# A change to a kernel

A Trainium2 kernel in raw Bass. Each change is traced through the code before it is run; then its result is given, and at the end why.

## The inputs

From the reference program:

~~~python
D_MODEL = 1024
BATCH = 1
SEQ = 512
DEPTH = 1
DEC_BATCH = 8
DEC_SEQ = 1
PAST_LEN = 4096
PAGE_SIZE = 128
RET_HEADS = 4
RET_DK = 128
RET_DV = 128
RET_WIDTH = RET_HEADS * RET_DV
SSD_HEADS = 8
SSD_HEAD_DIM = 64
SSD_WIDTH = SSD_HEADS * SSD_HEAD_DIM
SSD_GROUPS = 2
SSD_STATE = 128
CONV_WIDTH = 4
CONV_CH = SSD_WIDTH + 2 * SSD_GROUPS * SSD_STATE
MIX_WIDTH = RET_WIDTH + SSD_WIDTH
CHUNK = 128
MEM_TOKENS = 256
X_HEADS = 4
X_HEAD_DIM = D_MODEL // X_HEADS
D_FF = 2816
ROPE_BASE = 10000.0
EPS = 1e-6
Q_END = RET_HEADS * RET_DK
K_END = Q_END + RET_HEADS * RET_DK
V_END = K_END + RET_WIDTH
G_END = V_END + RET_WIDTH
Z_END = G_END + SSD_WIDTH
XBC_END = Z_END + CONV_CH
IN_PROJ_WIDTH = XBC_END + SSD_HEADS
kernel_name = 'hymba_retnet_ssd_macaron_memxattn_step'
~~~

The reference program's inputs, by name, type and shape:

~~~text
x_prompt: float32 [1, 512, 1024]
x_sample: float32 [8, 1, 1024]
mem_prompt: float32 [1, 256, 1024]
state_ret: float32 [1, 8, 4, 128, 128]
state_ssm: float32 [1, 8, 8, 64, 128]
state_conv: float32 [1, 8, 3, 1024]
cache_mem_k: float32 [1, 8, 256, 4, 256]
cache_mem_v: float32 [1, 8, 256, 4, 256]
ffn1_norm: float32 [1, 1024]
ffn1_w1: float32 [1, 1024, 2816]
ffn1_w3: float32 [1, 1024, 2816]
ffn1_w2: float32 [1, 2816, 1024]
mix_norm: float32 [1, 1024]
w_in: float32 [1, 1024, 3592]
ret_gn_gain: float32 [1, 512]
conv_w: float32 [1, 4, 1024]
conv_b: float32 [1, 1024]
dt_bias: float32 [1, 8]
A_log: float32 [1, 8]
D_skip: float32 [1, 8]
ssd_norm: float32 [1, 512]
w_out: float32 [1, 1024, 1024]
x_norm: float32 [1, 1024]
mem_norm: float32 [1, 1024]
w_xq: float32 [1, 1024, 1024]
w_xk: float32 [1, 1024, 1024]
w_xv: float32 [1, 1024, 1024]
w_xo: float32 [1, 1024, 1024]
ffn2_norm: float32 [1, 1024]
ffn2_w1: float32 [1, 1024, 2816]
ffn2_w3: float32 [1, 1024, 2816]
ffn2_w2: float32 [1, 2816, 1024]
final_norm: float32 [1024]
~~~

## The kernel

This version passes the check below. Parts that the changes do not touch are left out, as marked.

~~~python
from contextlib import ExitStack
import numpy as np
import concourse.bass as bass
from concourse import mybir
F32 = mybir.dt.float32
F32R = mybir.dt.float32r
ALU = mybir.AluOpType
ACT = mybir.ActivationFunctionType
AX_X = mybir.AxisListType.X
P = 128
D = 1024
DT = D // P
SEQ = 512
NS = 8
T = NS + SEQ
HT = T // 2
BANK = 512
# ... lines 18 to 21 left out
HS = 8
HP = 64
SG = 2
CH = 128
# ... lines 26 to 56 left out
SPLIT_LIST = [("ffn1", 8), ("mix", 8), ("mem", 8), ("ret", 4), ("ssd", 4), ("x", 8), ("ffn2", 8)]
# ... lines 58 to 60 left out
        self.name, self.units, self.cols, self.u0, self.freed = name, units, cols, u0, freed
# ... lines 62 to 64 left out
    for name, units, cols, tiles in STAGE_LIST:
# ... lines 66 to 74 left out
STAGES, UNITS = make_stages()
# ... lines 76 to 80 left out
SPLIT0 = starts(SPLIT_LIST, 0)
SPLIT_TILES = dict(SPLIT_LIST)
MADE0 = starts(MADE_LIST, 0)
def tables():
# ... lines 85 to 103 left out
    square = np.concatenate([eye, np.ones((P, P)), small], 1)
# ... lines 105 to 109 left out
def build(nc, A, PLAN=("ffn1", "mix", "xattn", "ffn2")):
    ctx = ExitStack()
    with ctx:
        def sb(name, shape, dt=F32, stack=ctx):
            return stack.enter_context(nc.sbuf_tensor(name, shape, dt))
        def sem(name):
            return ctx.enter_context(nc.semaphore(name))
        ps = ctx.enter_context(nc.psum_tensor("ps", [P, 8 * BANK], F32))
        def bank(b, n=BANK, at=0, rows=P, row0=0):
            return ps[row0:row0 + rows, b * BANK + at:b * BANK + at + n]
        def half(b, x):
            return ps[:, (b + x) * BANK:(b + x) * BANK + HT]
        def tile_halves(b):
            return ps[:, b * BANK:(b + 2) * BANK].rearrange("p (a c) -> p a c", a=2)[:, :, 0:HT]
        def two(ap):
            return ap.rearrange("p (a c) -> p a c", a=2)
# ... lines 126 to 128 left out
        x_hi = sb("x_hi", [P, DT, T], F32R)
        x_lo = sb("x_lo", [P, DT, T], F32R)
# ... lines 131 to 133 left out
        gains = sb("gains", [P, 6 * DT + HR + HR])
        square = sb("square", [P, 2 * P + 8])
        xf = sb("xf", [P, 2, T])
        sq = sb("sq", [P, 2, T])
        sq_sum = sb("sq_sum", [P, T])
# ... lines 139 to 141 left out
        ident, ones = (square[:, i * P:(i + 1) * P] for i in range(2))
        inv_d, inv_512, inv_p, eps = (square[:, 2 * P + i:2 * P + i + 1] for i in range(4))
# ... lines 144 to 150 left out
        mix = ExitStack()
# ... lines 152 to 164 left out
        cx, qx_a, oa_hi = region("cx", HT4, [("cx", [P, 4, T])], [("qx_a", [P, 4, T])], [("oa_hi", [P, 4, T])])
        cb, ssd_hi, qx_b, ob_hi = region("cb", HT4, [("cb", [P, 4, T])], [("ssd_hi", [P, 4, T])],
# ... lines 167 to 205 left out
        wdt_hi = sb("wdt_hi", [P, DT * HS], F32R, mix)
        wdt_lo = sb("wdt_lo", [P, DT * HS], F32R, mix)
# ... lines 208 to 226 left out
        y_rows = cb[0:NS, 0, NS:T]
        q_mask, c_mask = cb[:, 1, NS:NS + HR * NS * NS], cb[:, 1, NS + HR * NS * NS:NS + (HR + SG) * NS * NS]
        gn_inv, gn_inv_s = cb[0:HR, 2, NS:T], cb[0:HR, 3, NS:2 * NS]
        c_smp = cb[:, 3, 2 * NS:2 * NS + NS * NS + HR * HR]
        own_column, pick_mean = c_smp[:, 0:NS * NS], c_smp[:, NS * NS:NS * NS + HR * HR]
        pick_h = flat(x_hi)[0:HR, DT * MEM:DT * MEM + HR * P].rearrange("p (h c) -> p h c", h=HR)
        inv_hi, inv_lo = (flat(t)[0:HR, DT * MEM + HR * P:DT * MEM + HR * P + T] for t in (x_hi, x_lo))
# ... lines 234 to 240 stand in the diff
        w_lo = sem("w_lo")
        unit_done = sem("unit_done")
# ... lines 243 to 245 left out
        sq_done = sem("sq_done")
        sq_added = sem("sq_added")
# ... lines 248 to 255 left out
        x_lo_done = sem("x_lo_done")
# ... lines 257 to 259 left out
        def unit_hi(v, j, cols):
            nc.scalar.wait_ge(w_loaded[j % RAW], w_load_count(v, j))
            nc.scalar.wait_ge(unit_done, v - RING + 1)
            nc.scalar.activation(w_hi_t[j][:, 0:cols], w_raw[j % RAW][:, 0:cols], ACT.Copy).then_inc(w_hi, 1)
# ... lines 264 to 281 left out
        def split_first(v):
            nc.scalar.wait_ge(w_loaded[v % RAW], 16 * (v // RAW + 1))
            nc.scalar.activation(w_hi_t[v][:, 0:UNIT_COLS[v]], w_raw[v % RAW][:, 0:UNIT_COLS[v]],
                                 ACT.Copy).then_inc(w_hi, 1)
        def turns(eng, stage, body):
            first = 1 if stage.u0 == 0 else 0
            if stage.loops > 2:
                if first:
                    body(0)
                with eng.Fori(first, stage.loops - 1) as i:
                    body(i)
                body(stage.loops - 1)
            else:
                for i in range(stage.loops):
                    body(i)
        def three(out, w_h, w_l, m_h, m_l, start, stop):
# ... lines 298 to 304 stand in the diff
                if ready:
                    nc.tensor.wait_ge(ready[0], ready[1] + k0 + kk + 1)
                w_h, w_l = (w[slot][:, kk * P:(kk + 1) * P] for w in (w_hi_t, w_lo_t))
                m_h, m_l = operand(k0 + kk)
                s, e = first and kk == 0, last and kk == blocks - 1
# ... lines 310 to 319 stand in the diff
                    b = 2 * (tile % 2)
                    first, last = j % per_tile == 0, j % per_tile == per_tile - 1
                    nc.tensor.wait_ge(w_lo, u + 1)
                    if first:
# ... lines 324 to 357 stand in the diff
                return [(t * P, P, t * P) for t in range(MT)]
            return [(NS + c * CH, CH, c * CH) for c in range(NCH)] + [(0, NS, SEQ)]
        def norm_rows_pe(name, inv_n):
            w, r = NORM_COLS[name], NORM_AT[name]
            nc.tensor.wait_ge(sq_added, SQ0[name] + NORM_TILES[name] + 1)
            for t, (c0, _, _) in enumerate(row_tiles(w)):
                mm = nc.tensor.matmul(bank(6, 1, t), sq_sum[:, c0:c0 + P], inv_n, start=True, stop=True)
            mm.then_inc(rows_done, 1)
# ... lines 366 to 381 left out
        def norm_spread_pe(name):
            nc.tensor.wait_ge(diag_done, NORM_AT[name] + 1)
            for t, (_, n, to) in enumerate(row_tiles(NORM_COLS[name])):
                mm = nc.tensor.matmul(ps[:, 4 * BANK + to:4 * BANK + to + n], ones, diag[:, t, 0:n],
                                      start=True, stop=True)
            mm.then_inc(spread_done, 1)
        def norm_rstd_act(name):
# ... lines 389 to 393 left out
            nc.scalar.activation(rstd[:, lead:w], ps[:, 4 * BANK:4 * BANK + w - lead], ACT.Copy).then_inc(rstd_done, 1)
        def gained_hi(name, k, source, dest):
            nc.scalar.activation(dest, source, ACT.Copy, scale=gain(name, k)).then_inc(x_hi_done, 1)
        def gained_lo(name, k, source, hi, dest, count):
            nc.vector.wait_ge(x_hi_done, count)
            nc.vector.scalar_tensor_tensor(out=dest, in0=source, scalar=gain(name, k), in1=f32(hi), op0=ALU.mult,
                                           op1=ALU.subtract).then_inc(x_lo_done, 1)
        def made_hi_act(name, dest):
            for k in range(SPLIT_TILES[name]):
                nc.scalar.wait_ge(xf_done, MADE0[name] + k + 1)
                nc.scalar.activation(dest(k), xf[:, k % 2, :], ACT.Copy).then_inc(x_hi_done, 1)
        def made_dve(name, make, dest_hi, dest_lo):
            s0, n = SPLIT0[name], SPLIT_TILES[name]
            for k in range(n + 1):
                if k < n:
                    nc.vector.wait_ge(x_lo_done, s0 + k - 1)
                    make(k, xf[:, k % 2, :]).then_inc(xf_done, 1)
                if k:
                    nc.vector.wait_ge(x_hi_done, s0 + k)
                    nc.vector.tensor_tensor(dest_lo(k - 1), xf[:, (k - 1) % 2, :], f32(dest_hi(k - 1)),
                                            ALU.subtract).then_inc(x_lo_done, 1)
        def normed(name, source, w=T):
            def make(k, out):
                return nc.vector.scalar_tensor_tensor(out=out, in0=source(k), scalar=gain(name, k),
                                                      in1=rstd[:, 0:w], op0=ALU.mult, op1=ALU.mult)
# ... lines 419 to 426 stand in the diff
        def norm_of_h_dve(name):
            norm_diag_dve(name)
            nc.vector.wait_ge(rstd_done, NORM_AT[name] + 1)
        def h_tile_act(name, n, i=None):
            k = n if i is None else i * 2 + n
            norm_square(name, n, h[:, k, :], i)
            if isinstance(k, int):
                nc.scalar.activation(x_hi[:, k, :], h[:, k, :], ACT.Copy, scale=gain(name, k)).then_inc(x_hi_done, 1)
            else:
                nc.scalar.activation(x_hi[:, k, :], h[:, k, :], ACT.Copy,
                                     scale=gains[:, bass.ds(k + GAIN0[name], 1)]).then_inc(x_hi_done, 1)
        def h_tile_dve(name, n, i=None):
            k = n if i is None else i * 2 + n
            g = gain(name, k) if isinstance(k, int) else gains[:, bass.ds(k + GAIN0[name], 1)]
            nc.vector.wait_ge(x_hi_done, k + (SPLIT0[name] + 1))
            nc.vector.scalar_tensor_tensor(out=x_lo[:, k, :], in0=h[:, k, :], scalar=g, in1=f32(x_hi[:, k, :]),
                                           op0=ALU.mult, op1=ALU.subtract).then_inc(x_lo_done, 1)
            norm_add(name, n, i)
# ... lines 445 to 451 stand in the diff
            norm_of_h_act(norm)
            def up_turn(i):
                for j in range(RING):
                    jj = j // 2
                    if j % 2 == 0:
                        ahead(unit_hi, up, i, j)
                        nc.scalar.wait_ge(pair_free[0], i * 2 + (up.freed + jj + 1))
                        nc.scalar.activation(sq[:, 0, :], sq[:, 0, :], ACT.Silu).then_inc(silu_done, 1)
                    else:
                        ahead(unit_hi, up, i, j)
                        nc.scalar.wait_ge(gu_done, i * 2 + (f * FT + jj + 1))
                        nc.scalar.activation(gu_hi[:, i * 2 + jj, :], xf[:, jj, :], ACT.Copy).then_inc(gu_hi_done, 1)
# ... lines 464 to 474 left out
        def ffn_dve(up, down, norm, next_norm, f):
            up, down = STAGES[up], STAGES[down]
            norm_of_h_dve(norm)
            def up_turn(i):
                for j in range(RING):
                    ahead(unit_lo, up, i, j)
                    jj, product = j // 2, xf[:, j // 2, :]
                    nc.vector.wait_ge(unit_done, i * RING + (up.u0 + j + 1))
# ... lines 483 to 490 left out
                    nc.vector.wait_ge(pair_free[1], i * 2 + (up.freed + jj + 1))
                    nc.vector.wait_ge(silu_done, i * 2 + (f * FT + jj + 1))
                    nc.vector.tensor_tensor(product, product, sq[:, 0, :], ALU.mult).then_inc(gu_done, 1)
# ... lines 494 to 496 left out
            def down_turn(i):
                for j in range(RING):
                    ahead(unit_lo, down, i, j)
                    if j % 2:
                        tile = h[:, i * 2 + j // 2, :]
                        nc.vector.wait_ge(unit_done, i * RING + (down.u0 + j + 1))
# ... lines 503 to 507 left out
            norm_clear()
# ... lines 509 to 512 left out
        dt_w_lo = sem("dt_w_lo")
        dve_step = sem("dve_step")
        act_step = sem("act_step")
# ... lines 516 to 521 stand in the diff
        dt_one = sem("dt_one")
        dt_log = sem("dt_log")
# ... lines 524 to 526 left out
        xc_done = sem("xc_done")
        conv_s_sum = sem("conv_s_sum")
# ... lines 529 to 559 left out
        W_QK, W_V, W_XBC, W_GZ = (STAGES[n] for n in ("qk", "v", "xbc", "gz"))
        W_XK, W_XV, W_OUT = (STAGES[n] for n in ("xk", "xv", "out"))
        class Own:
            def __init__(self, eng, s):
                self.eng, self.sem, self.n = eng, s, 0
            def do(self, ins):
                self.n += 1
                ins.then_inc(self.sem, 1)
                self.eng.wait_ge(self.sem, self.n)
        own_v, own_a, own_p = Own(nc.vector, dve_step), Own(nc.scalar, act_step), Own(nc.gpsimd, pool_step)
        def v4(ap, n=HR):
            return ap.rearrange("p (h c) -> p h c", h=n)
        def qk_dve():
            nc.vector.wait_ge(mix_loaded, 96)
            for a in range(2):
                ins = nc.vector.tensor_tensor(rope[:, a, :], rope[:, a, :], rstd[:, :], ALU.mult)
            own_v.do(ins)
            for j in range(8):
# ... lines 578 to 580 left out
                nc.vector.wait_ge(unit_done, W_QK.u0 + j + 1)
                if j:
                    nc.vector.wait_ge(rot_done, j)
                for lo, hi in ((0, 64), (64, 0)):
                    src = ps[hi:hi + 64, b * BANK:(b + 2) * BANK].rearrange("p (a c) -> p a c", a=2)[:, :, 0:HT]
                    nc.vector.tensor_tensor(two(xf[lo:lo + 64, 0, :]), src, two(rope[hi:hi + 64, 1, :]), ALU.mult)
                nc.vector.tensor_tensor(two(xf[:, 1, :]), tile_halves(b), two(rope[:, 0, :]),
                                        ALU.mult).then_inc(pair_free[pr], 1)
                nc.vector.wait_ge(pair_free[pr], W_QK.freed + j // 2 + 1)
                nc.vector.tensor_tensor(out, xf[:, 0, :], xf[:, 1, :], ALU.add).then_inc(rot_done, 1)
        def qk_act():
            for j in range(8):
                ahead(unit_hi, W_QK, j // RING, j % RING)
# ... lines 594 to 599 stand in the diff
                nc.tensor.wait_ge(w_lo, W_V.u0 + j + 1)
                for t in range(TOKT):
                    for kk in range(2):
                        k = 2 * j + kk
                        x_h, x_l = x_hi[:, k, token_cols(t)], x_lo[:, k, token_cols(t)]
# ... lines 605 to 616 stand in the diff
            nc.scalar.activation(wdt_hi[:, :], wdt[:, :], ACT.Copy).then_inc(dt_w_hi, 1)
# ... lines 618 to 623 stand in the diff
                if t % 2:
                    ins.then_inc(pair_free[t // 2], 1)
            nc.scalar.activation(vs[:, :], bank(4, rows=NS), ACT.Copy,
# ... lines 627 to 631 left out
        def v_dve():
            nc.vector.wait_ge(dt_w_hi, 1)
            nc.vector.tensor_tensor(wdt_lo[:, :], wdt[:, :], f32(wdt_hi[:, :]), ALU.subtract).then_inc(dt_w_lo, 1)
            for j in range(4):
                ahead(unit_lo, W_V, 0, j)
            do = own_v.do
# ... lines 638 to 673 left out
        def ret_b_pe(c):
# ... lines 675 to 678 left out
            for i in range(HR):
                cut = slice(i * P, (i + 1) * P)
# ... lines 681 to 684 left out
            for i in range(HR):
                cut = slice(i * P, (i + 1) * P)
# ... lines 687 to 698 left out
        def ret_b_dve(c):
# ... lines 700 to 704 left out
            for i in range(HR):
                cut = slice(i * P, (i + 1) * P)
                ins = nc.vector.scalar_tensor_tensor(out=ret_s[:, c % 2, cut], in0=ret_s[:, (c - 1) % 2, cut],
                                                     scalar=CDEC[i], in1=bank(7, P, i * P), op0=ALU.mult, op1=ALU.add)
            ins.then_inc(ret_s_done, 1)
        def ret_b_act(c):
            nc.scalar.wait_ge(ret_b, c + 1)
            nc.scalar.activation(q_t[:, :, chunk(c)], v4(bank(6)), ACT.Copy).then_inc(ret_y, 1)
        def xbc_pe():
            def after(j):
                (ret_b_pe if j % 2 else ret_a_pe)(j // 2)
            gemm(W_XBC, x_tiles, x_lo_done, SPLIT0["mix"], after=after)
        def xbc_act():
            nc.scalar.wait_ge(pads_clear, 1)
            def silu(n):
                nc.scalar.wait_ge(conv_done, n + 1)
                nc.scalar.activation(conv_tile(n)[:, NS:T], sq[:, n % 2, 0:SEQ], ACT.Silu).then_inc(xc_done, 1)
            for j in range(8):
                ahead(unit_hi, W_XBC, j // RING, j % RING)
                if j:
                    silu(j - 1)
# ... lines 726 to 737 stand in the diff
            for j in range(8):
                ahead(unit_lo, W_XBC, j // RING, j % RING)
                acc = sq[:, j % 2, 0:SEQ]
                b, pr, lead = 2 * (j % 2), j % 2, TAPS - 1
                nc.vector.wait_ge(unit_done, W_XBC.u0 + j + 1)
                if j >= 2:
                    nc.vector.wait_ge(last_kept, j - 1)
                nc.vector.tensor_tensor(conv_in[:, j % 2, lead:lead + HT - NS], ps[:, b * BANK + NS:b * BANK + HT],
# ... lines 746 to 751 left out
                if j >= 2:
                    nc.vector.wait_ge(xc_done, j - 1)
                do(nc.vector.tensor_scalar(acc, conv_in[:, j % 2, 0:SEQ], conv_w[:, 0, j:j + 1],
                                           conv_b[:, j:j + 1], ALU.mult, ALU.add))
                for t in range(1, TAPS):
                    ins = nc.vector.scalar_tensor_tensor(out=acc, in0=conv_in[:, j % 2, t:t + SEQ],
                                                         scalar=conv_w[:, t, j:j + 1], in1=acc,
                                                         op0=ALU.mult, op1=ALU.add)
                    if t < TAPS - 1:
                        do(ins)
                ins.then_inc(conv_done, 1)
                nc.vector.tensor_copy(conv_last[:, j, :], conv_in[:, j % 2, SEQ:SEQ + TAPS - 1]).then_inc(last_kept, 1)
                if j % 2 == 0:
# ... lines 765 to 770 stand in the diff
                                       conv_s[:, :, :].rearrange("p t (n b) -> p (t n) b", b=NS),
                                       small[:, 0:TAPS * 8].unsqueeze(2).to_broadcast([P, TAPS * 8, NS]), ALU.mult))
            do(nc.vector.tensor_reduce(total, taps.rearrange("p (t x) -> p x t", t=TAPS), AX_X, ALU.add))
# ... lines 774 to 779 stand in the diff
            nc.tensor.matmul(bank(4, NCH * HS), upper, a_dt[:, 0:NCH * HS], start=True, stop=True)
            nc.tensor.matmul(bank(4, NCH * HS, NCH * HS), ones, a_dt[:, 0:NCH * HS],
# ... lines 782 to 789 left out
        def cum_act():
            nc.scalar.wait_ge(cum_diff, 1)
            nc.scalar.activation(decay[:, :, :], decay[:, :, :], ACT.Exp).then_inc(decay_done, 1)
        def ssd_a_pe(c):
            if c == 0:
                nc.tensor.wait_ge(xc_done, 9)
                nc.tensor.wait_ge(cum_diff, 1)
                nc.tensor.wait_ge(ret_y, NCH)
                nc.tensor.wait_ge(ret_s_done, NCH)
            else:
                nc.tensor.wait_ge(ssd_y, c)
# ... lines 801 to 804 left out
            for i in range(4):
                nc.tensor.transpose(bank(4, P, i * P), cx[:, i, chunk(c)], ident)
# ... lines 807 to 814 left out
        def ssd_b_pe(c):
# ... lines 816 to 821 left out
            for i in range(HS):
                out = bank(4, CH, (i // 2) * CH, rows=HP, row0=HP * (i % 2))
                cut, wide = slice(i * HP, (i + 1) * HP), slice(i * CH, (i + 1) * CH)
# ... lines 825 to 831 left out
        def ssd_a_dve(c):
# ... lines 833 to 840 left out
            for i in range(HS):
                ins = nc.vector.scalar_tensor_tensor(out=ssd_l[:, i * CH:(i + 1) * CH],
# ... lines 843 to 847 left out
            for g in range(SG):
                w = v4(ssd_l[:, g * 4 * CH:(g + 1) * 4 * CH], 4)
                ins = nc.vector.tensor_tensor(w, bank(5, CH, (SG + g) * CH).unsqueeze(1).to_broadcast([P, 4, CH]), w,
                                              ALU.mult)
            ins.then_inc(ssd_w_done, 1)
        def ssd_b_dve(c):
            nc.vector.wait_ge(ssd_b, c + 1)
            for i in range(4):
                ins = nc.vector.scalar_tensor_tensor(out=cx[:, i, chunk(c)], in0=cx[:, i, chunk(c)],
# ... lines 857 to 864 left out
        def ssd_a_act(c):
# ... lines 866 to 869 left out
            nc.scalar.activation(b_tok[:, :], bank(5, SG * P), ACT.Copy).then_inc(b_tok_done, 1)
            nc.scalar.wait_ge(lmat_raw, c + 1)
            nc.scalar.activation(ssd_l[:, :], ssd_l[:, :], ACT.Exp).then_inc(lmat_done, 1)
        def ssd_pool(c):
            heads = slice(c * HS, (c + 1) * HS)
            nc.gpsimd.wait_ge(ea_done, c + 1)
            for g in range(SG):
                e = v4(ssd_e[:, g * 4 * CH:(g + 1) * 4 * CH], 4)
                ins = nc.gpsimd.tensor_tensor(e, e, cb[:, SG + g, chunk(c)].unsqueeze(1).to_broadcast([P, 4, CH]),
# ... lines 879 to 893 left out
        def au_pool(c):
# ... lines 895 to 901 stand in the diff
                                    a_dt[:, c * HS:(c + 1) * HS].unsqueeze(2).to_broadcast([P, HS, CH]),
                                    ALU.mult).then_inc(au_done, 1)
        def gz_pe():
            cum_pe()
            def after(j):
                (ssd_b_pe if j % 2 else ssd_a_pe)(j // 2)
            gemm(W_GZ, x_tiles, x_lo_done, SPLIT0["mix"], after=after)
        def gz_act():
            cum_act()
            for j in range(8):
                ahead(unit_hi, W_GZ, j // RING, j % RING)
# ... lines 913 to 918 stand in the diff
                    mem_square(j - 1)
                    mem_square(j)
        def gz_dve():
            cum_dve()
            norm_clear()
            for j in range(8):
                ahead(unit_lo, W_GZ, j // RING, j % RING)
                out = g_t[:, j, :] if j < 4 else z_t[:, j - 4, :]
# ... lines 927 to 932 stand in the diff
                    norm_add("mem", j - 1)
                    norm_add("mem", j)
                    ssd_b_dve(j // 2)
        def mem_square(n):
            if n == 0:
                nc.scalar.wait_ge(mem_loaded, 16)
            norm_square("mem", n, mem_t[:, n, :])
# ... lines 940 to 1024 left out
        def masks_dve():
# ... lines 1026 to 1029 left out
            for out, source, n in ((q_mask, q_t[:, :, 0:NS], HR), (c_mask, cb[:, SG:2 * SG, 0:NS], SG)):
                ins = nc.vector.tensor_tensor(out.rearrange("p (h a b) -> p h a b", h=n, a=NS),
# ... lines 1032 to 1083 left out
        def sm_r_dve():
            nc.vector.wait_ge(y_back, 2)
            for i in range(4):
                ins = nc.vector.scalar_tensor_tensor(out=cx[:, i, 0:NS], in0=cx[:, i, 0:NS], scalar=d_skip[:, i:i + 1],
# ... lines 1088 to 1169 left out
        def gn_gate_dve(i):
            nc.vector.wait_ge(gn_squared, i + 1)
            for k, c in ((i, slice(NS, T)),) if i < HR else [(k, slice(0, NS)) for k in range(HR)]:
                ins = nc.vector.scalar_tensor_tensor(out=q_t[:, k, c], in0=q_t[:, k, c], scalar=gain("ret", k),
# ... lines 1174 to 1198 left out
        def gn_spread_pe(i):
# ... lines 1200 to 1205 left out
            for a in range(2):
                cols = slice(a * HT, (a + 1) * HT)
# ... lines 1208 to 1245 left out
        def gated_add_dve(n):
            nc.vector.wait_ge(sq_done, SQD0["ssd"] + n + 1)
            nc.vector.wait_ge(sq_added, SQ0["ssd"] + n + 1)
            if n < 4:
                ins = nc.vector.tensor_tensor(sq_sum[:, NS:T], sq_sum[:, NS:T], sq[:, n % 2, 0:SEQ], ALU.add)
# ... lines 1251 to 1256 left out
        def slots(engine):
            steps = {n: [] for n in range(16)}
# ... lines 1259 to 1309 left out
        def xkv_pe():
            steps = slots("pe")
            def after(j):
# ... lines 1313 to 1317 left out
            for k in range(8):
                nc.tensor.wait_ge(w_lo, W_XV.u0 + k + 1)
                m_h, m_l = mem_tiles(k)
                for mt in range(MT):
                    for a in range(2):
                        cut, wide = slice(mt * P, (mt + 1) * P), slice(a * BANK, (a + 1) * BANK)
# ... lines 1324 to 1327 left out
        def xkv_act():
# ... lines 1329 to 1335 left out
            steps = slots("act")
# ... lines 1337 to 1349 left out
        def xkv_dve():
# ... lines 1351 to 1354 left out
            steps = slots("dve")
# ... lines 1356 to 1414 left out
        W_XQ, W_XO = STAGES["xq"], STAGES["xo"]
        NROW = NS * XH
        def q_rows_pe(i):
            for pr in range(2):
                nc.tensor.wait_ge(pair_free[pr], W_XQ.freed + i + 1)
            if i:
                nc.tensor.wait_ge(cache_used, 2 * i - 1)
            for d in range(2):
                mm = nc.tensor.transpose(bank(4, P, d * P, rows=NS), qx(2 * i + d)[:, 0:NS], ident)
            mm.then_inc(qr_done, 1)
        def q_rows_act(i):
# ... lines 1426 to 1428 left out
            nc.scalar.activation(qr_hi[:, :], bank(4, MEM, rows=NS), ACT.Copy).then_inc(qr_hi_done, 1)
# ... lines 1430 to 1433 left out
        def q_spread_pe(i):
            nc.tensor.wait_ge(qr_lo_done, i + 1)
            if i == 0:
                nc.tensor.wait_ge(picks_made, 1)
            for b in range(NS):
                if i and b == 4:
                    nc.tensor.wait_ge(cache_used, 2 * i)
                out = ps[:, 4 * BANK + b * MEM:4 * BANK + (b + 1) * MEM]
                nc.tensor.matmul(out, pick_q_hi[:, b, :], qr_lo[:, :], start=True, stop=False)
                mm = nc.tensor.matmul(out, pick_q_hi[:, b, :], qr_hi[:, :], start=False, stop=True)
                if b % 4 == 3:
                    mm.then_inc(qb_done, 1)
        def s_scores_dve(i):
            for n in (2 * i, 2 * i + 1):
                nc.vector.wait_ge(cache_loaded[n % 3], 16 * (n // 3 + 1))
                nc.vector.wait_ge(qb_done, n + 1)
                for q in range(4):
                    b = 4 * (n % 2) + q
                    for m in range(MT):
                        keys, at = cache[:, n % 3, (q * MT + m) * MEM:(q * MT + m + 1) * MEM], m * NROW + b * XH + i
                        ins = nc.vector.tensor_tensor_reduce(keys, keys, ps[:, 4 * BANK + b * MEM:4 * BANK + (b + 1) * MEM],
# ... lines 1455 to 1469 stand in the diff
                if j >= 2 and j % 2 == 0:
                    q_rows_act(j // 2 - 1)
        def xq_dve():
            for j in range(8):
                ahead(unit_lo, W_XQ, j // RING, j % RING)
                nc.vector.wait_ge(unit_done, W_XQ.u0 + j + 1)
                nc.vector.tensor_tensor(two(qx(j)), tile_halves(2 * (j % 2)), two(rstd[:, :]),
# ... lines 1477 to 1479 left out
        def picks_pool():
            nc.gpsimd.wait_ge(unit_done, W_OUT.u0 + 8)
            nc.gpsimd.tensor_tensor(pick_q_hi[:, :, :], ident[0:NS, 0:NS].unsqueeze(2).to_broadcast([NS, NS, P]),
                                    ones[0:NS, :].unsqueeze(1).to_broadcast([NS, NS, P]), ALU.mult).then_inc(picks_made, 1)
        def pick_rows_pool():
            nc.gpsimd.wait_ge(unit_done, W_XQ.u0 + 8)
# ... lines 1486 to 1623 left out
        def so_dve():
            nc.vector.wait_ge(so_hi, 1)
            for a, (hi, lo) in enumerate(((oa_hi, oa_lo), (ob_hi, ob_lo))):
                ins = nc.vector.tensor_tensor(lo[:, :, 0:NS], v4(att_c[:, 1, a * 4 * NS:(a + 1) * 4 * NS]),
# ... lines 1628 to 1680 left out
        def final_dve():
            norm_diag_dve("final")
            nc.vector.wait_ge(rstd_done, NORM_AT["final"] + 1)
            nc.vector.wait_ge(unit_done, UNITS)
            for k in range(DT):
                normed("final", lambda k: h[:, k, :])(k, y_out[:, k, :]).then_inc(xf_done, 1)
        LAST_UNIT = [UNITS if len(PLAN) == 4 else STAGES[{"ffn1": "qk", "mix": "xq", "xattn": "up2"}[PLAN[-1]]].u0]
        block = ctx.enter_context(nc.Block())
        def load_unit(v, j, src, cols, first=False):
            if not first:
                nc.sync.wait_ge(w_lo, v - RAW + 1)
# ... lines 1692 to 1698 stand in the diff
                    break
                src = A["w_" + name]
                head = RAW if st.u0 == 0 else 0
                for n in range(head):
                    load_unit(n, n, src[n], st.cols, first=True)
                    if n == 0:
# ... lines 1705 to 1711 stand in the diff
                                  src[bass.ds(i * 2 + j, 1)].rearrange("o p c -> (o p) c"), st.cols)
            r = NORM_AT["final"]
            if len(PLAN) == 4:
                for k in range(0, DT, 2):
                    sp.wait_ge(xf_done, MADE0["final"] + k + 2)
                    sp.dma_start(A["o_y"][:, k:k + 2, :], y_out[:, k:k + 2, :]).then_inc(y_stored, 16)
                sp.wait_ge(y_stored, 16 * (DT // 2))
        @block.scalar
# ... lines 1720 to 1733 stand in the diff
                qk_act()
                v_act()
# ... lines 1736 to 1744 left out
            if len(PLAN) > 3:
                act.wait_ge(mem_stored, 32)
                ffn_act("up2", "down2", "ffn2", "final", 1)
                norm_rows_act("final")
# ... lines 1749 to 1761 stand in the diff
                qk_dve()
                v_dve()
# ... lines 1764 to 1772 left out
            if len(PLAN) > 3:
                dve.wait_ge(mem_stored, 32)
                ffn_dve("up2", "down2", "ffn2", "final", 1)
# ... lines 1776 to 1785 stand in the diff
                xkv_pe()
                gemm(W_OUT, out_tiles, x_lo_done, SPLIT0["ret"])
            if len(PLAN) > 2:
                xq_pe()
                att_pe()
                gemm(W_XO, o_tiles, o_lo, 0)
            if len(PLAN) > 3:
                ffn_pe("up2", "down2", "ffn2", 1)
                norm_rows_pe("final", inv_d)
# ... lines 1795 to 1800 stand in the diff
                                 (small[:, :], "small"), (wdt[:, :], "wdt"), (conv_s[:, 0:TAPS - 1, :], "conv_s")):
                    pool.dma_start(dst, A[src]).then_inc(mix_loaded, 16)
                nc.gpsimd.memset(conv_in[:, :, 0:TAPS - 1], 0.0).then_inc(pads_clear, 1)
                pool.wait_ge(ret_s_done, NCH)
                pool.dma_start(A["o_ret_p"], ret_s[:, (NCH - 1) % 2, :]).then_inc(ret_stored, 16)
                pool.wait_ge(ret_stored, 16)
                pool.dma_start(mem_t[:, :, :], A["memT"]).then_inc(mem_loaded, 16)
# ... lines 1808 to 1811 left out
                pool.dma_start(A["o_ssm_p"], ssd_s[:, :]).then_inc(ssm_stored, 16)
                pool.wait_ge(ssm_stored, 16)
                pool.wait_ge(conv_s_sum, 1)
                pool.dma_start(A["o_conv_p"], conv_last[:, :, :]).then_inc(ssm_stored, 16)
                pool.dma_start(A["o_conv_s"], conv_s[:, 1:TAPS, :]).then_inc(ssm_stored, 16)
                smp_pool()
                pool.wait_ge(rs_loaded[0], 32)
            if len(PLAN) > 2:
                pool.wait_ge(unit_done, W_XK.u0 + 8)
                for pr in range(2):
                    pool.wait_ge(pair_free[pr], W_XV.freed)
                pool.dma_start(A["o_mem_k"], mem_k[:, :, :]).then_inc(mem_stored, 16)
                for pr in range(2):
                    pool.wait_ge(pair_free[pr], W_OUT.freed)
                pool.dma_start(A["o_mem_v"], mem_v[:, :, :]).then_inc(mem_stored, 16)
# ... lines 1827 to 1837 left out
def lay_out(i):
# ... lines 1839 to 1845 left out
    for f in ("1", "2"):
        up = [tiled(i[f"ffn{f}_w{w}"][0]) for w in ("1", "3")]
# ... lines 1848 to 1885 left out
def kernel(**inputs):
# ... lines 1887 to 1891 left out
    A = {n[3:]: nc.dram_tensor(n, a.shape, F32, kind="ExternalInput").ap() for n, a in arrays.items()}
    for n, shape in OUTS.items():
        A[n] = nc.dram_tensor(n, shape, F32, kind="ExternalOutput").ap()
# ... lines 1895 to 1897 left out
~~~

## The check

Each version is built for the chip and then run in the instruction-level simulator with its race detector on. The run must end, and the outputs must be finite and agree with the reference within bounds. A version can fail by a data race, a semaphore race, a deadlock, NaN or inf, wrong values, a read of memory that it has not written, or a refusal by the build. The simulator fills memory that was never written with NaN and refuses most reads of bytes that still belong to an earlier tile. The race detector takes semaphore waits and drains, with what follows from them, as order. Queue order serves between TensorE's matmuls and transposes, except in the row-tile case below; on another engine it does not order a compute instruction's write after an earlier compute instruction's read, whatever the distance. It also counts as data races, when nothing orders them, two engines on one PSUM bank and 32-partition quadrant, reads included; two matmuls from different row tiles of one tiling mode into one bank and quadrant; and two Pool instructions in which different Q7 cores both read or both write the same 16 partitions, the cores being counted from each operand's start partition. A wait on an engine's compute instruction covers its earlier compute instructions. Most reads of SBUF or PSUM bytes last written under another tensor's name are refused, padding included.

## Change 1, to the kernel above

~~~diff
--- before.py
+++ after.py
@@ -234,7 +234,8 @@
         pick_r = flat(x_hi)[0:NS * XH, 0:NS * XH * P].rearrange("p (r c) -> p r c", r=NS * XH)
         sr_hi, sr_lo = (flat(x_lo)[0:NS * XH, i * MEM:(i + 1) * MEM] for i in range(2))
         mix.close()
-        consts_loaded = sem("consts_loaded")
+        gains_loaded = sem("gains_loaded")
+        square_loaded = sem("square_loaded")
         h_loaded = [sem(f"h_loaded{i}") for i in range(4)]
         w_loaded = [sem(f"w_loaded{i}") for i in range(RAW)]
         w_hi = sem("w_hi")
@@ -298,7 +299,7 @@
             nc.tensor.matmul(out, w_h, m_l, start=start, stop=False)
             nc.tensor.matmul(out, w_l, m_h, start=False, stop=False)
             return nc.tensor.matmul(out, w_h, m_h, start=False, stop=stop)
-        def tile_products(slot, blocks, b, operand, k0, first, last, width=T, ready=None):
+        def tile_products(slot, blocks, b, operand, k0, first, last, width=T, ready=None, within=None):
             n = width // 2 if width > BANK else width
             mm = None
             for kk in range(blocks):
@@ -310,10 +311,12 @@
                 for a in range(width // n):
                     cut = slice(a * n, (a + 1) * n)
                     mm = three(ps[:, (b + a) * BANK:(b + a) * BANK + n], w_h, w_l, m_h[:, cut], m_l[:, cut], s, e)
+                if within and kk == blocks // 2:
+                    within()
             return mm
-        def gemm(stage, operand, ready, ready0, per_tile=1, width=T, after=None, after_first=None):
+        def gemm(stage, operand, ready, ready0, per_tile=1, width=T, after=None, norm=None):
             blocks = stage.cols // P
-            def turn(i, steps=None):
+            def turn(i, norm=None):
                 for j in range(RING):
                     u = i * RING + (stage.u0 + j)
                     tile = j // per_tile
@@ -324,34 +327,35 @@
                         nc.tensor.wait_ge(pair_free[tile % 2],
                                           i * (RING // per_tile // 2) + (stage.freed + tile // 2))
                     tile_products(j, blocks, b, operand, (j % per_tile) * blocks, first, last, width,
-                                  (ready, ready0) if tile == 0 else None).then_inc(unit_done, 1)
+                                  (ready, ready0) if tile == 0 else None,
+                                  (lambda: norm_spread_pe(norm)) if norm and j == 1 else None).then_inc(unit_done, 1)
+                    if norm and j == 0:
+                        norm_rows_pe(norm, inv_d)
                     if after:
                         after(i * RING + j)
-                    elif steps and j in steps:
-                        steps[j]()
             if after:
                 for i in range(stage.loops):
-                    turn(i)
-            elif after_first:
-                turn(0, after_first)
+                    turn(i, norm if i == 0 else None)
+            elif norm:
+                turn(0, norm)
                 with nc.tensor.Fori(1, stage.loops) as i:
                     turn(i)
             else:
                 with nc.tensor.Fori(0, stage.loops) as i:
                     turn(i)
-        def norm_clear():
-            nc.vector.memset(sq_sum[:, :], 0.0).then_inc(sq_added, 1)
+        def norm_clear(eng=nc.vector):
+            eng.memset(sq_sum[:, :], 0.0).then_inc(sq_added, 1)
         def norm_square(name, n, source, i=None):
             w = NORM_COLS[name]
             nc.scalar.wait_ge(sq_added, SQ0[name] + n if i is None else i * 2 + (SQ0[name] + n))
             nc.scalar.activation(sq[:, n % 2, 0:w], source, ACT.Square).then_inc(sq_done, 1)
         SQD0 = starts(NORM_LIST, 0)
-        def norm_add(name, n, i=None):
+        def norm_add(name, n, i=None, eng=nc.vector):
             w = NORM_COLS[name]
             a, b = SQD0[name] + n + 1, SQ0[name] + n + 1
-            nc.vector.wait_ge(sq_done, a if i is None else i * 2 + a)
-            nc.vector.wait_ge(sq_added, b if i is None else i * 2 + b)
-            nc.vector.tensor_tensor(sq_sum[:, 0:w], sq_sum[:, 0:w], sq[:, n % 2, 0:w],
+            eng.wait_ge(sq_done, a if i is None else i * 2 + a)
+            eng.wait_ge(sq_added, b if i is None else i * 2 + b)
+            eng.tensor_tensor(sq_sum[:, 0:w], sq_sum[:, 0:w], sq[:, n % 2, 0:w],
                                     ALU.add).then_inc(sq_added, 1)
         def row_tiles(w):
             if w == MEM:
@@ -419,8 +423,6 @@
             return make
         def x_tiles(k):
             return x_hi[:, k, :], x_lo[:, k, :]
-        def norm_steps_pe(name):
-            return {0: lambda: norm_rows_pe(name, inv_d), 1: lambda: norm_spread_pe(name)}
         def norm_of_h_act(name):
             norm_rows_act(name)
             norm_rstd_act(name)
@@ -445,7 +447,7 @@
         silu_done = sem("silu_done")
         gu_done = sem("gu_done")
         def ffn_pe(up, down, norm, f):
-            gemm(STAGES[up], x_tiles, x_lo_done, SPLIT0[norm], after_first=norm_steps_pe(norm))
+            gemm(STAGES[up], x_tiles, x_lo_done, SPLIT0[norm], norm=norm)
             gemm(STAGES[down], lambda k: (gu_hi[:, k, :], gu_lo[:, k, :]), gu_lo_done, f * FT, per_tile=2)
         def ffn_act(up, down, norm, next_norm, f):
             up, down = STAGES[up], STAGES[down]
@@ -516,6 +518,8 @@
         pool_step = sem("pool_step")
         rot_done = sem("rot_done")
         vs_done = sem("vs_done")
+        dt_first = sem("dt_first")
+        dt_copied = sem("dt_copied")
         dt_raw = sem("dt_raw")
         dt_abs = sem("dt_abs")
         dt_exp = sem("dt_exp")
@@ -594,6 +598,15 @@
         def token_cols(t):
             return chunk(t) if t < NCH else slice(0, P)
         def v_pe():
+            nc.tensor.wait_ge(dt_w_lo, 1)
+            nc.tensor.wait_ge(rot_done, 4)
+            for k in range(DT):
+                cut = slice(k * HS, (k + 1) * HS)
+                for a in range(2):
+                    cols = slice(a * HT, (a + 1) * HT)
+                    mm = three(bank(6 + a, HT, rows=HS), wdt_hi[:, cut], wdt_lo[:, cut], x_hi[:, k, cols],
+                               x_lo[:, k, cols], k == 0, k == DT - 1)
+            mm.then_inc(dt_first, 1)
             for pr in range(2):
                 nc.tensor.wait_ge(pair_free[pr], W_V.freed)
             for j in range(4):
@@ -605,12 +618,9 @@
                         w_h, w_l = (w[j][:, kk * BANK:(kk + 1) * BANK] for w in (w_hi_t, w_lo_t))
                         mm = three(bank(t), x_h, x_l, w_h, w_l, k == 0, k == DT - 1)
                 mm.then_inc(unit_done, 1)
-            nc.tensor.wait_ge(dt_w_lo, 1)
+            nc.tensor.wait_ge(dt_copied, 1)
             for t in range(TOKT):
-                for k in range(DT):
-                    x_h, x_l = x_hi[:, k, token_cols(t)], x_lo[:, k, token_cols(t)]
-                    cut = slice(k * HS, (k + 1) * HS)
-                    mm = three(bank(5, HS, t * HS), x_h, x_l, wdt_hi[:, cut], wdt_lo[:, cut], k == 0, k == DT - 1)
+                mm = nc.tensor.transpose(bank(5, HS, t * HS), xf[0:HS, 0, token_cols(t)], ident[0:HS, 0:HS])
             mm.then_inc(dt_raw, 1)
         def v_act():
             nc.scalar.wait_ge(mix_loaded, 96)
@@ -618,6 +628,10 @@
             nc.scalar.activation(a_exp[:, :], a_log, ACT.Exp).then_inc(a_exp_done, 1)
             for j in range(4):
                 ahead(unit_hi, W_V, 0, j)
+                if j == 0:
+                    nc.scalar.wait_ge(dt_first, 1)
+                    nc.scalar.wait_ge(rot_done, 8)
+                    nc.scalar.activation(two(xf[0:HS, 0, :]), tile_halves(6)[0:HS], ACT.Copy).then_inc(dt_copied, 1)
             nc.scalar.wait_ge(unit_done, W_V.u0 + 4)
             for t in range(NCH):
                 ins = nc.scalar.activation(v_t[:, t, :], bank(t), ACT.Copy, scale=row_std[:, 1, t:t + 1])
@@ -726,12 +740,6 @@
                 if j % 2:
                     ret_b_act(j // 2)
             silu(7)
-            nc.scalar.wait_ge(conv_s_sum, 1)
-            for n, out in enumerate((cx, cb)):
-                ins = nc.scalar.activation(out[:, :, 0:NS],
-                                           xf[:, 1, n * 4 * NS:(n + 1) * 4 * NS].rearrange("p (n b) -> p n b", b=NS),
-                                           ACT.Silu)
-            ins.then_inc(xc_done, 1)
         def xbc_dve():
             do = own_v.do
             nc.vector.wait_ge(pads_clear, 1)
@@ -765,6 +773,8 @@
                     ret_a_dve(j // 2)
                 else:
                     ret_b_dve(j // 2)
+        def conv_s_dve():
+            do = own_v.do
             taps = xf[:, 0, 0:TAPS * 8 * NS]
             total = xf[:, 1, 0:8 * NS]
             do(nc.vector.tensor_tensor(taps.rearrange("p (x b) -> p x b", b=NS),
@@ -774,6 +784,13 @@
             nc.vector.tensor_tensor(total.rearrange("p (n b) -> p n b", b=NS),
                                     total.rearrange("p (n b) -> p n b", b=NS),
                                     conv_b.unsqueeze(2).to_broadcast([P, 8, NS]), ALU.add).then_inc(conv_s_sum, 1)
+        def conv_s_act():
+            nc.scalar.wait_ge(conv_s_sum, 1)
+            for n, out in enumerate((cx, cb)):
+                ins = nc.scalar.activation(out[:, :, 0:NS],
+                                           xf[:, 1, n * 4 * NS:(n + 1) * 4 * NS].rearrange("p (n b) -> p n b", b=NS),
+                                           ACT.Silu)
+            ins.then_inc(xc_done, 1)
         def cum_pe():
             nc.tensor.wait_ge(dt_done, 1)
             nc.tensor.wait_ge(ret_w_done, NCH)
@@ -895,7 +912,6 @@
             if c == 0:
                 nc.gpsimd.wait_ge(dt_done, 1)
                 nc.gpsimd.wait_ge(ret_b, NCH)
-                nc.gpsimd.wait_ge(xc_done, 9)
             else:
                 nc.gpsimd.wait_ge(ssd_a, c)
             nc.gpsimd.tensor_tensor(v4(ssd_au[:, :], HS), upper.unsqueeze(1).to_broadcast([P, HS, CH]),
@@ -913,6 +929,8 @@
                 out = g_t[:, j, :] if j < 4 else z_t[:, j - 4, :]
                 nc.scalar.wait_ge(pair_free[j % 2], W_GZ.freed + j // 2 + 1)
                 nc.scalar.activation(out, out, ACT.Silu).then_inc(gates_done, 1)
+                if j == 1:
+                    conv_s_act()
                 if j % 2 == 0:
                     ssd_a_act(j // 2)
                 else:
@@ -927,6 +945,8 @@
                 nc.vector.wait_ge(unit_done, W_GZ.u0 + j + 1)
                 nc.vector.tensor_tensor(two(out), tile_halves(2 * (j % 2)), two(rstd[:, :]),
                                         ALU.mult).then_inc(pair_free[j % 2], 1)
+                if j == 1:
+                    conv_s_dve()
                 if j % 2 == 0:
                     ssd_a_dve(j // 2)
                 else:
@@ -1455,15 +1475,10 @@
                                                              1.0, 0.0, ALU.mult, ALU.add, att_c[:, 0, at:at + 1])
                 ins.then_inc(cache_used, 1)
         def xq_pe():
-            steps = norm_steps_pe("x")
             def after(j):
-                if j < 2:
-                    steps[j]()
-                elif j % 2 == 0:
-                    q_rows_pe(j // 2 - 1)
-                else:
-                    q_spread_pe(j // 2 - 1)
-            gemm(W_XQ, x_tiles, x_lo_done, SPLIT0["x"], after=after)
+                if j >= 2:
+                    (q_spread_pe if j % 2 else q_rows_pe)(j // 2 - 1)
+            gemm(W_XQ, x_tiles, x_lo_done, SPLIT0["x"], after=after, norm="x")
         def xq_act():
             for j in range(8):
                 ahead(unit_hi, W_XQ, j // RING, j % RING)
@@ -1692,7 +1707,7 @@
             nc.sync.dma_start(w_raw[j % RAW][:, 0:cols], src).then_inc(w_loaded[j % RAW], 16)
         @block.sync
         def _(sp):
-            sp.dma_start(gains[:, :], A["gains"]).then_inc(consts_loaded, 16)
+            sp.dma_start(gains[:, :], A["gains"]).then_inc(gains_loaded, 16)
             sp.dma_start(h[:, 0:2, :], A["xT"][:, 0:2, :]).then_inc(h_loaded[0], 16)
             for name, st in STAGES.items():
                 if st.u0 >= LAST_UNIT[0]:
@@ -1705,7 +1720,7 @@
                         for q in range(1, 4):
                             sp.dma_start(h[:, 2 * q:2 * q + 2, :], A["xT"][:, 2 * q:2 * q + 2, :]).then_inc(h_loaded[q], 16)
                     else:
-                        sp.dma_start(square[:, :], A["c_square"]).then_inc(consts_loaded, 16)
+                        sp.dma_start(square[:, :], A["c_square"]).then_inc(square_loaded, 16)
                 with sp.Fori(head // 2, st.units // 2) as i:
                     for j in range(2):
                         load_unit(i * 2 + (st.u0 + j), (st.u0 + j) % 2,
@@ -1720,14 +1735,16 @@
         def _(act):
             act.sem_inc(pair_free[0], 1)
             act.sem_inc(pair_free[1], 1)
-            act.wait_ge(consts_loaded, 32)
             split_first(0)
+            act.wait_ge(gains_loaded, 16)
             for n in range(DT):
                 if n % 2 == 0:
                     act.wait_ge(h_loaded[n // 2], 16)
-                h_tile_act("ffn1", n)
-                if n in (0, 4):
+                gained_hi("ffn1", n, h[:, n, :], x_hi[:, n, :])
+                norm_square("ffn1", n, h[:, n, :])
+                if n in (1, 5):
                     split_first(1 + n // 4)
+            act.wait_ge(square_loaded, 16)
             ffn_act("up1", "down1", "ffn1", "mix", 0)
             if len(PLAN) > 1:
                 norm_of_h_act("mix")
@@ -1749,13 +1766,13 @@
                 norm_rstd_act("final")
         @block.vector
         def _(dve):
-            norm_clear()
-            dve.wait_ge(consts_loaded, 32)
             unit_lo(0, 0, UNIT_COLS[0])
+            dve.wait_ge(gains_loaded, 16)
             for n in range(DT):
-                h_tile_dve("ffn1", n)
-                if n in (0, 4):
+                gained_lo("ffn1", n, h[:, n, :], x_hi[:, n, :], x_lo[:, n, :], n + 1)
+                if n in (1, 5):
                     unit_lo(1 + n // 4, 1 + n // 4, UNIT_COLS[1])
+            dve.wait_ge(square_loaded, 16)
             ffn_dve("up1", "down1", "ffn1", "mix", 0)
             if len(PLAN) > 1:
                 norm_of_h_dve("mix")
@@ -1776,10 +1793,10 @@
                 final_dve()
         @block.tensor
         def _(pe):
-            pe.wait_ge(consts_loaded, 32)
+            pe.wait_ge(square_loaded, 16)
             ffn_pe("up1", "down1", "ffn1", 0)
             if len(PLAN) > 1:
-                gemm(W_QK, x_tiles, x_lo_done, SPLIT0["mix"], after_first=norm_steps_pe("mix"))
+                gemm(W_QK, x_tiles, x_lo_done, SPLIT0["mix"], norm="mix")
                 v_pe()
                 xbc_pe()
                 gz_pe()
@@ -1795,6 +1812,9 @@
                 norm_spread_pe("final")
         @block.gpsimd
         def _(pool):
+            norm_clear(pool)
+            for n in range(DT):
+                norm_add("ffn1", n, eng=pool)
             if len(PLAN) > 1:
                 pool.wait_ge(unit_done, U_MIX)
                 for dst, src in ((rope[:, :, :], "c_rope"), (c_ret[:, :], "c_ret"), (triangle[:, :], "c_triangle"),
~~~

### Trace

1. Hunks in order.
   - `consts_loaded` becomes `gains_loaded` and `square_loaded`.
   - `tile_products` gains `within`, called after block `blocks // 2`. `gemm` gains `norm` in place of `after_first`, with rows (bank 6) after unit 0 and spread (banks 4, 5) inside unit 1.
   - `norm_clear` and `norm_add` take an engine (`sq_sum`, `sq`, `sq_added`). `norm_steps_pe` goes and `ffn_pe` passes `norm=`.
   - New semaphores are `dt_first` and `dt_copied`.
   - `v_pe` computes dt transposed into banks 6, 7 (rows 0:8), and `v_act` copies it to `xf[0:HS, 0, :]`. Five transposes then go to bank 5.
   - `xbc_act` loses its `conv_s_sum` block, which becomes `conv_s_act`. The tail of `xbc_dve` becomes `conv_s_dve`. Both are called at j == 1 of gz.
   - `au_pool` loses `wait_ge(xc_done, 9)`.
   - `xq_pe` uses `norm="x"`.
   - Start-up on sync, scalar, vector and tensor is rearranged, and Pool does the ffn1 sums.

2. Constants. `gains` is read by scalar after `act.wait_ge(gains_loaded, 16)` and by vector after its own wait. `square` is waited for on scalar, vector and tensor before the norm chain. In the printed lines Pool reads `ident` and `ones` only in `picks_pool`, after a `unit_done` that the tensor engine raised past its own `square_loaded` wait. Each semaphore now counts one DMA, so 16 means landed.

3. Pool sums for ffn1. `norm_clear(pool)` makes `sq_added` 1. `norm_add` n waits `sq_done >= n+1` and `sq_added >= n+1`, assuming SQ0 and SQD0 start at 0.
   - n=0: waits 1 and 1, ends at 2. n=1: waits 2 and 2, ends at 3. n=7: waits 8 and 8, ends at 9.
   - `norm_square` n=2 reuses slot 0 and waits `sq_added >= 2`, which is add 0 finished.
   - Each Pool step waits for its own previous increment, and both operands start at partition 0, so each core keeps its own 16 partitions.
   - Could vector's later `norm_clear()` collide with these? It follows `norm_of_h_dve`, whose chain runs through `rows_done`, and the matmul behind that waited on `sq_added` 9. All operands are SBUF, which suits Pool.

4. Start-up order. Scalar does `split_first(0)`, tiles 0 and 1, then `split_first(1)`; vector does `unit_lo(0)`, tiles 0 and 1, then unit 1. Unit 2's load waits `w_lo >= v - RAW + 1`, and vector gives the early counts without needing the tensor engine. `split_first(2)` sits after tile 5 on both engines. No cycle appears.

5. Spread inside unit 1. With 8 blocks it runs after kk == 4, while banks 2 and 3 hold an open group. The spread's `start=True` clears bits only in banks 4 and 5, since per the Trainium skill's PSUM page a first matmul clears only its own 2 KiB bank. `mm` is reassigned by kk 5 to 7, so `unit_done` sits on the true last matmul. The `diag_done` wait asks for the same producers as before, at an earlier point. The lambda is called at once, so its binding is sound.

6. dt in `v_pe`. Does the wait on `dt_w_lo` cycle? Scalar makes `wdt_hi` in `v_act`, and vector makes `wdt_lo` first thing in `v_dve`, after the eight rotations. Those need only QK units, which the tensor engine has already issued.
   - Bank 6 was read by scalar for the row norms; `rot_done` 4 follows `rstd_done`, so that read is ordered.
   - Shapes: stationary [128, 8], moving [128, 260], output [8, 260]. The copy is [8, 2, 260] on both sides. Each transpose takes [8, 128] and gives [128, 8].
   - The copy waits `rot_done` 8, after which the rotary code no longer uses `xf`. `dt_copied` orders the transposes and later use of banks 6 and 7.
   - Lines 638 to 673 are left out, so any other use of `xf` there is unseen.

7. The moved conv step: who waits for its result? `conv_s_act` ends with `ins.then_inc(xc_done, 1)`. `xbc_act` calls `silu(j - 1)` for j = 1..7 and then `silu(7)`, which is eight increments. So `xc_done` is 8 when xbc ends, and the ninth comes only from `conv_s_act`.
   The `au_pool` wait for 9 was removed, but `ssd_a_pe` still prints, for c == 0, `nc.tensor.wait_ge(xc_done, 9)`. The hunk offsets on both sides of it agree (774 to 784 plus 7 added lines gives 17, and 895 to 912 is 17), so that function is unaltered.

8. Run gz by hand.
   - Tensor: `gemm(W_GZ, ..., after=after)` issues unit 0 with `unit_done` = W_GZ.u0 + 1. It then calls `after(0)`, which is `ssd_a_pe(0)`, and stops at `xc_done >= 9` with the value at 8. Unit 1 is behind it on the same queue.
   - Vector, j = 0: takes unit 0, then `ssd_a_dve(0)`, whose waits are partly unseen. At the latest, j = 1 does `nc.vector.wait_ge(unit_done, W_GZ.u0 + j + 1)`, that is u0 + 2. `conv_s_dve()` comes after this line.
   - Scalar, j = 1: waits `pair_free[1]` at W_GZ.freed + 1, which vector raises only after unit 1. `conv_s_act()` comes after that wait and also waits `conv_s_sum`, which vector has not raised.

   The cycle is: tensor needs `xc_done` 9 from scalar; scalar needs `conv_s_sum` from vector; vector needs `unit_done` u0 + 2 from tensor, and that unit is queued behind the wait.

9. Can anything break the cycle? Reordering inside the tensor engine does not help: the skill's TensorE page lets only LDWEIGHTS move ahead, and MATMULs keep program order, so unit 1's completion cannot pass the blocked wait. A tenth source of `xc_done` is not printed, and the passing code's 8 + 1 equals the constant 9. The cycle holds on every schedule.

10. Remaining places. Removing Pool's wait on 9 costs nothing visible, since `ssd_au` is built from `upper` and `a_dt`. `xq_pe` keeps its order: j=2 gives rows 0, j=3 spread 0, j=7 spread 2.

11. Weighing. Start-up, the norm spread and the dt rewrite show no closed fault, and all first come before gz. The first certain fault is the three-engine wait cycle at `ssd_a_pe(0)`. The forecast is that the run stops there, with tensor, vector and scalar waiting on one another.

Verdict before the run: it deadlocks (chance of passing: 3 in 100).

### Result

The version deadlocked.

~~~text
DeadlockException: Deadlock detected!
simulate(): machine quiescent with 22 timeline(s) still parked — deadlock:
  core 0 I-1971: parked on SemWait { wait: SyncWait { sync_type: semaphore, id: 162, ant_name: Some("ssd_a"), wait_mode: sem_ge_imm, wait_value: Some(1), wait_reg: None }, receive_overhead_ns: 7 }
  core 0 I-4881: parked on SemWait { wait: SyncWait { sync_type: semaphore, id: 148, ant_name: Some("xc_done"), wait_mode: sem_ge_imm, wait_value: Some(9), wait_reg: None }, receive_overhead_ns: 12 }
  core 0 I-7866: parked on SemWait { wait: SyncWait { sync_type: semaphore, id: 167, ant_name: Some("ea_done"), wait_mode: sem_ge_imm, wait_value: Some(1), wait_reg: None }, receive_overhead_ns: 35 }
[cut]
~~~

## Trying a fix

Steps 7 to 9 found it: "I-4881", parked on "xc_done" 9, is `ssd_a_pe(0)`; the list is cut. A repair in `ssd_a_pe` must ask 8 there, the prompt conv tiles, and keep 9 for later chunks, so that `conv_s_act` stays ordered before later tensor work.

~~~diff
--- before.py
+++ after.py
@@ -810,9 +810,10 @@
         def ssd_a_pe(c):
             if c == 0:
-                nc.tensor.wait_ge(xc_done, 9)
+                nc.tensor.wait_ge(xc_done, 8)
                 nc.tensor.wait_ge(cum_diff, 1)
                 nc.tensor.wait_ge(ret_y, NCH)
                 nc.tensor.wait_ge(ret_s_done, NCH)
             else:
+                nc.tensor.wait_ge(xc_done, 9)
                 nc.tensor.wait_ge(ssd_y, c)
                 nc.tensor.wait_ge(ssd_s_done, c)
~~~

Eight increments exist when xbc ends, so chunk 0 proceeds. `ssd_a_pe(1)` follows units 1 and 2, while `conv_s_act` needs only unit 1, so the wait for 9 closes no cycle. The ninth increment comes after the tensor wait for 8, through unit 1. Left-out users of `xf` near the moved step, or a hidden wait for 9, are the remaining risk; the run likely passes. Chance of passing: 85 in 100.

The patched version passed the check.

The run confirms that 8 at chunk 0 cures the deadlock; the version was not run on a chip. The added `wait_ge(xc_done, 9)` is no part of the cure. That a repair "must" keep 9 is unproven: `ssd_a_pe` shows a read of `cx[:, i, chunk(c)]`, and that this leaves out `0:NS` is likely, `chunk` being left out. It may add no order for chunk 1 either: on vector, `ssd_b_dve(0)` stands behind `norm_add("mem", 0)`, whose square scalar makes after `conv_s_act`. If `ssd_b_dve` raises `ssd_y`, which is likely but left out, the wait for `ssd_y` at 1 already covers `conv_s_act`. For later chunks the wait adds nothing, since chunk 1 has already waited for the same count.

## Why change 1 failed

A wait may count only increments whose producers can run without work queued behind that wait. The rule comes from the code's counts and queue order. Before the change `xbc_act` made the ninth increment after `silu(7)`, fed by the tail of `xbc_dve`, and neither needed a gz unit. A chip would hang as well (not run): the Trainium skill's hang-debugging page lists unsatisfiable semaphore waits as a cause.

The trace in hindsight. The forecast of a deadlock was right, and steps 7 and 8 decided it.

Step 2's claim that Pool reads the constants "only in `picks_pool`" does not cover the left-out Pool bodies, and step 6's bank 6 order rests on the left-out body of `norm_rows_act`. Step 4 is wrong in one name: after tile 5 vector calls `unit_lo(2, ...)`, not `split_first(2)`; the order it argues from is the same. Step 8 left open where vector stops first, since part of `ssd_a_dve` is left out. Scalar too may stop before the waits that step 8 names, in `ssd_a_act(0)`. The message shows a wait on `ssd_a` at 1, but not its engine.

The patched version differs only in the `xc_done` waits of `ssd_a_pe`, so the simulator raised no objection to the start-up sums, the inner spread or the dt rewrite, in which steps 3 to 6 had found no fault. Step 6 had left open any use of `xf` in the left-out lines 638 to 673.

To carry over. When a change moves an increment later in the program, find every wait whose count includes it, and check that no engine waits for it ahead of work that the moved producer needs. Removing one such wait, as in `au_pool`, does not settle the others.
